# A change to a kernel

A Trainium2 kernel in raw Bass. Each change is traced through the code before it is run; then its result is given, and at the end why.

## The inputs

From the reference program:

~~~python
D_MODEL = 1024
BATCH = 1
SEQ = 512
DEPTH = 1
D_MIX = D_MODEL
D_LRU = D_MIX // 2
LRU_HEADS = 8
LRU_HEAD_DIM = D_LRU // LRU_HEADS
CONV_WIDTH = 4
LRU_C = 8.0
D_GLA = D_MIX - D_LRU
GLA_HEADS = 4
GLA_DV = D_GLA // GLA_HEADS
GLA_DK = GLA_DV // 2
GLA_GATE_RANK = 16
GLA_GATE_NORM = 16.0
GLA_CHUNK = 64
N_GROUPS = 4
EXPERTS_PER_GROUP = 8
N_EXPERTS = N_GROUPS * EXPERTS_PER_GROUP
TOP_K = 2
D_EXPERT = D_MODEL // 2
MOE_BLOCK = 256
D_IN_PROJ = 2 * D_LRU + 2 * GLA_HEADS * GLA_DK + 2 * D_GLA + GLA_GATE_RANK
EPS = 1e-6
NORM_EPS = 1e-6
PLE_DIM = 256
RW_HEADS = 8
RW_HEAD_DIM = 64
RW_WIDTH = RW_HEADS * RW_HEAD_DIM
RW_DECAY_LORA = 64
RW_ICLR_LORA = 64
RW_GATE_LORA = 128
RW_GN_EPS = 64e-5
RW_COLS = 3 * RW_WIDTH + 2 * RW_DECAY_LORA + 2 * RW_ICLR_LORA + RW_GATE_LORA
MLA_HEADS = 8
MLA_NOPE_DIM = 64
MLA_ROPE_DIM = 32
MLA_V_DIM = 64
MLA_QK_DIM = MLA_NOPE_DIM + MLA_ROPE_DIM
MLA_Q_RANK = 256
MLA_KV_RANK = 128
MLA_WIDTH = MLA_HEADS * MLA_V_DIM
Q_BLOCK = 128
def setup_inputs(seed=0):
    out = dict(first_inputs(seed))
    for name, value in second_inputs(seed + 1).items():
        if name != "x":
            out[name + "_2"] = value
    return out
def setup_inputs(seed=0):
    import zlib
    import numpy as np
    out = dict(_drawn_inputs(seed))
    spreads = {}
    factors = {'lru_br': 3.781,
     'gla_ba': 4.517,
     'b_coarse': 4.339,
     'b_fine': 3.286,
     'rw_w2_2': 23.03,
     'rw_a0_2': 3.059,
     'rw_gn_b_2': 22.791,
     'mla_g_qa_2': 7.237,
     'mla_g_kva_2': 2.732,
     'g_ple_2': 20.593,
     'rw_gn_w_2': 4.167}
    for name, (base, spread) in spreads.items():
        noise = np.random.default_rng([zlib.crc32(name.encode()), seed]).standard_normal(out[name].shape)
        drawn = base * np.exp(spread * noise) if base else spread * noise
        out[name] = __import__('jax').numpy.asarray(drawn.astype(out[name].dtype))
    for name, factor in factors.items():
        out[name] = (out[name] * factor).astype(out[name].dtype)
    return out
~~~

## The kernel

This version passes the check below. Parts that the changes do not touch are left out, as marked.

~~~python
import numpy as np
import concourse.bass as bass
from concourse import mybir
F32 = mybir.dt.float32
I32 = mybir.dt.int32
U32 = mybir.dt.uint32
ALU = mybir.AluOpType
ACT = mybir.ActivationFunctionType
AX = mybir.AxisListType.X
P = 128
T = 512
NT = 4
D = 1024
KD = 8
# ... lines 15 to 18 left out
NB = NE + NOV
NR = 9
RW = 2048
# ... lines 22 to 25 left out
class Engine:
    def __init__(self, sem, chain):
        self.sem, self.chain, self.items, self.last = sem, chain, [], None
# ... lines 29 to 35 left out
    def op(self, fn, *waits):
        self.wait(*waits)
        if self.chain:
            self.wait(self.last)
        t = Tok(self.sem)
        self.items.append((fn, t))
        self.last = t
        return t
    def dma(self, fn, lane, *waits):
        self.wait(*waits)
        t = lane.next()
        self.items.append((fn, t))
        return t
# ... lines 49 to 52 left out
    def begin(self, sem, flag):
# ... lines 54 to 59 left out
        self.main = (self.sem, self.last)
        self.sem = sem
        self.sems.append(sem)
    def end(self):
        self.items.append(("end", None))
        self.sem, self.last = self.main
# ... lines 66 to 71 left out
    def emit(self, e):
        own = {id(s) for s in self.sems}
        seen, before, cond = {}, {}, None
        regs, nreg = {}, 0
        def run(items, seen, form):
            for fn, t in items:
                if fn is None:
                    if seen.get(id(t.sem), 0) < t.val:
# ... lines 80 to 117 left out
class Lane:
    def __init__(self, sem):
        self.sem, self.n = sem, 0
    def next(self):
        self.n += 16
        t = Tok(self.sem, self.n)
        t.used = True
        return t
class Bank:
    def __init__(self, t):
        self.t, self.free = t, []
class Slot:
    def __init__(self, view, lane):
        self.view, self.lane, self.free, self.tok = view, lane, [], None
# ... lines 132 to 134 left out
def program(nc, I, out, stop=None):
    dbg = {}
    xbuf = nc.dram_tensor("xbuf", (T, D), F32, kind="Internal").ap()
    ybuf = nc.dram_tensor("ybuf", (NB * CAP, D), F32, kind="Internal").ap()
    top = [0]
# ... lines 140 to 142 left out
    banks = [Bank(t) for t in pst]
    PE = Engine(nc.alloc_semaphore("s_pe"), False)
    V = Engine(nc.alloc_semaphore("s_dve"), True)
    S = Engine(nc.alloc_semaphore("s_act"), True)
    G = Engine(nc.alloc_semaphore("s_pool"), True)
    SP = Engine(nc.alloc_semaphore("s_sp"), False)
    nlane = [0]
    lanes = []
    def lane(end=True):
        nlane[0] += 1
        ln = Lane(nc.alloc_semaphore(f"s_d{nlane[0]}"))
        if end:
            lanes.append(ln)
        return ln
    def alloc(*dims, parts=P):
        n = int(np.prod(dims))
        a = top[0]
        top[0] += n
        assert top[0] <= free_words, (top[0], free_words)
        return view(a, *dims, parts=parts)
# ... lines 163 to 172 left out
    def tt(E, o, a, b, op, *w):
        return E.op(lambda e: e.tensor_tensor(o, a, b, op), *w)
# ... lines 175 to 178 left out
    def stt(o, a, s, b, op0, op1, *w):
        return V.op(lambda e: e.scalar_tensor_tensor(out=o, in0=a, scalar=s, in1=b, op0=op0, op1=op1), *w)
# ... lines 181 to 184 left out
    def rcp(o, a, *w):
        return V.op(lambda e: e.reciprocal(o, a), *w)
    def act(o, a, f, *w, scale=1.0, bias=None, acc=None):
        kw = {}
        if bias is not None:
            kw["bias"] = bias
        if acc is not None:
            kw["accum_out"] = acc
        return S.op(lambda e: e.activation(o, a, f, scale=scale, **kw), *w)
    def mset(E, o, c, *w):
        return E.op(lambda e: e.memset(o, c), *w)
    def mm(o, l, r, start, stop_, *w):
        return PE.op(lambda e: e.matmul(o, l, r, start=start, stop=stop_), *w)
    def mma(o, l, r, start, stop_, *w):
        return PE.op(lambda e: e.matmul(o, l, r, start=start, stop=stop_, skip_group_check=True), *w)
    def tr(o, a, idn, *w):
        return PE.op(lambda e: e.transpose(o, a, idn), *w)
# ... lines 202 to 206 left out
    def barrier():
        last = [E.last for E in (PE, V, S, G)]
        for E in (PE, V, S, G):
            E.wait(*last)
        for b in banks:
            b.free = []
    def finish():
        SP.wait(*[Tok(ln.sem, ln.n) for ln in lanes if ln.n])
        for E in (PE, V, S, G, SP):
            E.number()
        with nc.Block() as block:
            @block.sync
            def _(e):
                SP.emit(e)
            @block.tensor
            def _(e):
                PE.emit(e)
            @block.vector
            def _(e):
                V.emit(e)
            @block.scalar
            def _(e):
                S.emit(e)
            @block.gpsimd
            def _(e):
                G.emit(e)
        return dbg
    slots = [Slot(alloc(RW), lane()) for _ in range(NR)]
    ring_pos = [0]
    def fetch(src, a, b):
        s = slots[ring_pos[0] % NR]
        assert ring_pos[0] < NR or s.free
        ring_pos[0] += 1
        v = s.view[:, 0:a * b].rearrange("p (a b) -> p a b", b=b)
        s.tok = SP.dma(lambda e: e.dma_start(v, src), s.lane, *s.free)
        s.free = []
        return s, v
    def cols(w, c0, n):
        return w[:, c0:c0 + n].rearrange("(j p) n -> p j n", p=P)
    ident = alloc(P)
# ... lines 247 to 259 left out
    epsc, onec, gnc = zcol[:, 0:1], zcol[:, 1:2], zcol[:, 2:3]
# ... lines 261 to 267 left out
    def columns(names, E):
        at, n = {}, 0
        for nm, c in names:
# ... lines 271 to 275 left out
        for nm, c in names:
            tok = E.dma(lambda e, nm=nm, c=c: e.dma_start(rt[at[nm]:at[nm] + c, :], rows(nm, c)), ln)
# ... lines 278 to 286 left out
    SP.wait(t_first)
# ... lines 288 to 290 left out
        x_t.append(S.dma(lambda e, t=t: e.dma_start(x[:, t, :], xr[:, t, :]), l_x[t], t_first))
    C2, turn_c2, _ = columns([("g_mix_2", 8), ("rw_mu_2", 15), ("rw_w0_2", 8), ("rw_a0_2", 8), ("rw_k_k_2", 4),
                        ("rw_k_a_2", 4), ("rw_r_k_2", 4), ("mla_g_qa_2", 2), ("mla_g_kva_2", 1),
                           ("g_ple_2", 8)], G)
    arena0 = None
    ss = alloc(NT)
    rs = alloc(NT)
    gt1 = alloc(D)
    gt2 = alloc(D)
# ... lines 300 to 306 left out
    def stats(junk, *w):
        for t in range(NT):
            act(junk, x[:, t, :], ACT.Square, *w, acc=ss[:, t:t + 1])
        a = act(rs[:, :], ss[:, :], ACT.Sqrt, scale=1.0 / D, bias=epsc)
        return rcp(rs[:, :], rs[:, :], a)
# ... lines 312 to 315 left out
    def turn(dst, src, tsrc, scale, bias, *w):
        for j in range(KD):
# ... lines 318 to 326 left out
            else:
                e = act(dst[:, j, :], b.t[:, :], ACT.Identity, tk, *w, scale=scale[:, j:j + 1],
                        bias=(bias[:, j:j + 1] if bias is not None else 0.0))
# ... lines 330 to 332 left out
    top[0] = arena0
    hT = alloc(KD, T)
# ... lines 335 to 356 left out
        b.free = [e]
# ... lines 358 to 366 left out
        b2.free = [e]
        return e
    def mod_rows(dst, which, b, b2):
        e = mod_row(which, b)
        for n in range(2):
# ... lines 372 to 375 left out
            e2 = tt(V, dst[:, n * 512:(n + 1) * 512], dst[:, n * 512:(n + 1) * 512], b2.t[:, :], ALU.add, tk, t_gt)
            b2.free = [e2]
        return e2
    def proj_T(b, w, c, t_w, *free, src=None, kd=KD, m=P, off=0):
        for k in range(kd):
            tk = mm(b.t[off:off + m, :], w[:, k, c:c + m], (hT if src is None else src)[:, k, :], k == 0, k == kd - 1,
                    *(list(t_w) + list(b.free) + list(free) if k == 0 else []))
        return tk
    top[0] = mark1
# ... lines 385 to 429 left out
    junk = hT.rearrange("p a b -> p (a b)")[:, 0:D]
    S.wait(*x_t)
    V.wait(*x_t)
    t_rs = stats(junk, t_const)
# ... lines 434 to 439 left out
        dbg.update(hT=hT)
# ... lines 441 to 446 left out
        tk = proj_T(banks[i], w, (i % 2) * P, [s.tok, *t_hT])
# ... lines 448 to 452 left out
    for i in range(4):
# ... lines 454 to 457 left out
        b.free = [t1]
# ... lines 459 to 465 left out
        b1, b2 = banks[4 + 2 * (i % 2)], banks[5 + 2 * (i % 2)]
        t1 = mm(b1.t[:, :], WR[:, i, :], xc[:, i, :], True, True, t_xc, t_wr, *b1.free)
        t2 = mm(b2.t[:, :], WI[:, i, :], xc[:, i, :], True, True, *b2.free)
        a1 = act(gr[:, i, :], b1.t[:, :], ACT.Sigmoid, t1, bias=C1["lru_br"][:, i:i + 1])
        a2 = act(gi[:, i, :], b2.t[:, :], ACT.Sigmoid, t2, bias=C1["lru_bi"][:, i:i + 1])
        b1.free, b2.free = [a1], [a2]
# ... lines 472 to 479 left out
        banks[i].free = [t_ge]
# ... lines 481 to 488 left out
        V.op(lambda e, i=i: e.tensor_tensor_scan(xc[:, i, :], gr[:, i, :], gi[:, i, :], 0.0, ALU.mult, ALU.add))
# ... lines 490 to 498 left out
        dbg.update(cat=cat, hT=hT)
        return finish()
    barrier()
    top[0] = mark1
# ... lines 503 to 511 left out
    top[0] = lg_end
    wr = view(arena0 + 8192, KD, 36)
# ... lines 514 to 517 left out
    t_wr2 = S.dma(lambda e: e.dma_start(brow[:, 4:36], I["b_fine"][0].partition_broadcast(P)), l_misc)
# ... lines 519 to 522 left out
    og = [alloc(4, P) for _ in range(2)]
# ... lines 524 to 531 left out
    tk = proj_T(b, wlr, 0, [t_wr], m=16)
    t1 = cp(V, lrT[0:16, :], b.t[0:16, :], tk)
    b.free = [t1]
    for i in range(2):
        b = banks[1 + i]
        tk = mm(b.t[:, :], wa2[0:16, i * P:(i + 1) * P], lrT[0:16, :], True, True, t1)
        t2 = ts(V, ls[:, i, :], b.t[:, :], C1["gla_ba"][:, i:i + 1], None, ALU.add, None, tk)
        b.free = [t2]
    stt(em[:, :, :], ls[:, :, :], -1.0, ls[:, :, :], ALU.mult, ALU.min)
    act(em[:, :, :], em[:, :, :], ACT.Exp, V.last)
    a1 = act(em[:, :, :], em[:, :, :], ACT.Ln, bias=onec)
    stt(ls[:, :, :], ls[:, :, :], 0.0, em[:, :, :], ALU.min, ALU.subtract, a1)
    for i in range(2):
        V.op(lambda e, i=i: e.tensor_tensor_scan(em[:, i, :], rmask, ls[:, i, :], 0.0, ALU.mult, ALU.add))
# ... lines 546 to 551 left out
    sq_, wq = fetch(cols(win, 1024, 256), KD, 256)
# ... lines 553 to 555 left out
        tk = proj_T(b, wq, i * P, [sq_.tok])
        e = stt(qd[:, i, :], b.t[:, :], 0.125, eb[:, i, :], ALU.mult, ALU.mult, tk, t_em)
        b.free = [e]
    sq_.free = [tk]
    for i in range(2):
        b = banks[5 + i]
        tk = proj_T(b, wk, i * P, [sk_.tok])
        tt(V, ki[:, i, :], b.t[:, :], em[:, i, :], ALU.mult, tk, t_ls)
        t_ke = tt(V, ke[:, i, :], b.t[:, :], ls[:, i, :], ALU.mult)
        b.free = [t_ke]
    sk_.free = [tk]
# ... lines 567 to 576 left out
        for s, _ in ws:
# ... lines 578 to 585 left out
        G.dma(lambda e, i=i, n=n: e.dma_start(
            ybuf[(NE + i) * CAP:(NE + i + n) * CAP, :].rearrange("(t p) d -> p t d", p=P), x[:, 0:n, :]), l_z, t_gg)
# ... lines 588 to 590 left out
    for t in range(NT):
        b = banks[3 + t % 2]
        for i in range(2):
            tk = tr(b.t[:, i * P:(i + 1) * P], ke[:, i, t * P:(t + 1) * P], ident, t_ke, *(b.free if i == 0 else []))
        t_kt = act(ket[:, t, :], b.t[:, 0:256], ACT.Copy, tk)
        b.free = [t_kt]
    t_st = mset(V, st[:, 0, :, :], 0.0)
    for c in range(7):
# ... lines 599 to 604 left out
        for i in range(2):
            t_st = stt(st[:, c + 1, i, :], st[:, c, i, :], eb[:, i, c * 64 + 63:c * 64 + 64],
                       b.t[:, i * P:(i + 1) * P], ALU.mult, ALU.add, tk)
        b.free = [t_st]
    tog = {}
    ggh = gg.rearrange("p t (i q e) -> p t q i e", q=2, e=P)
    for t in range(NT):
        sTt, ogt = sT[t % 2], og[t % 2]
# ... lines 613 to 622 left out
        for q in range(2):
# ... lines 624 to 633 left out
            a1 = act(ogt[:, 2 * q:2 * q + 2, :], b.t[:, 0:256].rearrange("p (h c) -> p h c", c=P), ACT.Copy, tk, *war)
# ... lines 635 to 637 left out
        a2 = act(hst[:, 1, :], hst[:, 0, :], ACT.Sqrt, V.last, scale=1.0 / P, bias=epsc)
        rcp(hst[:, 1, :], hst[:, 1, :], a2)
# ... lines 640 to 643 left out
        for h in range(4):
            tk = tr(b.t[:, h * P:(h + 1) * P], ogt[:, 2 * (h % 2) + h // 2, :], ident, t1, *(b.free if h == 0 else []))
        tog[t] = tk
        t_cat = act(cat[:, 4:8, t * P:(t + 1) * P], b.t[:, :].rearrange("p (h c) -> p h c", c=P), ACT.Copy, tk)
        b.free = [t_cat]
    t_catv = V.last
    V.wait(t_zf)
    h2T = view(arena0, KD, T)
    h2 = view(mark1 + 4096, NT, D)
    xnb = [st.rearrange("p c i e -> p (c i e)")[:, i * D:(i + 1) * D] for i in range(2)]
# ... lines 654 to 660 stand in the diff
            b = banks[n]
            for k in range(KD):
                tk = mm(b.t[:, 0:256], cat[:, k, t * P:(t + 1) * P], w[:, k, :], k == 0, k == KD - 1, s.tok, t_cat, t_catv,
                        *(b.free if k == 0 else []))
            s.free = [tk]
            e = tt(V, tmp[n % 2][:, 0:256], b.t[:, 0:256], gt1[:, n * 256:(n + 1) * 256], ALU.mult, tk)
            b.free = [e]
            e = tt(V, x[:, t, n * 256:(n + 1) * 256], x[:, t, n * 256:(n + 1) * 256], tmp[n % 2][:, 0:256], ALU.add)
        act(xnb[t % 2], x[:, t, :], ACT.Square, e, *f_xnb.get(t - 2, []), acc=ss[:, t:t + 1])
        a = act(rs[:, t:t + 1], ss[:, t:t + 1], ACT.Sqrt, scale=1.0 / D, bias=epsc)
        r = rcp(rs[:, t:t + 1], rs[:, t:t + 1], a)
        t_xnb[t] = act(xnb[t % 2], x[:, t, :], ACT.Copy, r, scale=rs[:, t:t + 1])
    def mix_turn(t):
        for n in range(2):
            b = banks[4 + n]
            for j in range(4):
                tk = tr(b.t[:, j * P:(j + 1) * P], xnb[t % 2][:, (4 * n + j) * P:(4 * n + j + 1) * P], ident, t_xnb[t],
                        *(b.free if j == 0 else []))
            o = h2T[:, 4 * n:4 * n + 4, t * P:(t + 1) * P]
            e = tt(V, o, b.t[:, :].rearrange("p (a b) -> p a b", b=P),
                   bc(modc[:, 3, 4 * n:4 * n + 4].unsqueeze(2), [P, 4, P]), ALU.mult, tk)
            b.free = [e]
# ... lines 683 to 690 stand in the diff
            a = act(h2[:, t, n * 512:(n + 1) * 512], b.t[:, :], ACT.Copy, tk)
            b.free = [a]
        t_h2.append(a)
    for t in range(NT + 2):
        if t < NT:
            mix_out(t)
# ... lines 697 to 700 left out
    l_sc = lane()
    t_hb = G.dma(lambda e: e.dma_start(xbuf.rearrange("(t p) d -> p t d", p=P), h2[:, :, :]), l_sc, *t_h2)
    if stop == "mix1":
        dbg.update(x=x, cat=cat)
        return finish()
    barrier()
    top[0] = arena0 + 8192 + (KD + 1) * 36
# ... lines 708 to 735 left out
    src = alloc(NB).bitcast(U32)
    moe_end = top[0]
# ... lines 738 to 741 left out
    ohs = alloc(8, P)
    ohb = alloc(8, NB)
    G.op(lambda e: e.iota(io4, [[1, 4]], base=0, channel_multiplier=0, allow_small_or_imprecise_dtypes=True))
    G.op(lambda e: e.iota(io32, [[1, NE]], base=0, channel_multiplier=0, allow_small_or_imprecise_dtypes=True))
# ... lines 746 to 756 stand in the diff
    co, fi = lgt[:, :, 0:4], lgt[:, :, 4:36].rearrange("p t (g e) -> p t e g", g=4)
    cmx, csm, gid, pg, dl, el = (sm[:, i, :] for i in range(6))
    cex = sm[:, 6:10, :].rearrange("p a b -> p (a b)").rearrange("p (t g) -> p t g", g=4)
    ctm = sm[:, 10:14, :].rearrange("p a b -> p (a b)").rearrange("p (t g) -> p t g", g=4)
# ... lines 761 to 764 left out
    a1 = act(ctm, cex, ACT.Exp, V.last)
    red(csm, ctm, ALU.add, a1)
    rcp(pg, csm)
    ts(V, ctm, cex, 0.0, -16.0, ALU.is_equal, ALU.mult)
    tt(V, ctm, ctm, bc(io4.unsqueeze(1), [P, NT, 4]), ALU.add, t_io)
# ... lines 770 to 776 left out
        V.op(lambda e, t=t: e.max(m8[:, t, :], f8[:, t, :]))
        V.op(lambda e, t=t: e.max_index(i8[:, t, :], m8[:, t, :], f8[:, t, :]))
    tt(V, dl, m8[:, :, 1], m8[:, :, 0], ALU.subtract)
    a1 = act(el, dl, ACT.Exp, V.last)
    ts(V, dl, el, 1.0, None, ALU.add, None, a1)
    rcp(dl, dl)
    tt(V, wts[:, 0, :], dl, pg, ALU.mult)
    tt(V, wts[:, 1, :], wts[:, 0, :], el, ALU.mult)
    for k, Mk in ((0, M1), (1, M2)):
        cp(V, rk[:, k, :], i8[:, :, k])
        stt(rk[:, k, :], gid, 8.0, rk[:, k, :], ALU.mult, ALU.add)
# ... lines 788 to 790 left out
    for t in range(NT + 1):
        for u in range(min(t + 1, NT)):
            tk = mm(b.t[:, t * NE:(t + 1) * NE], ltri if u == t else ones, M12[:, u, :], u == 0, u == min(t, NT - 1), t_M,
# ... lines 794 to 797 left out
    b.free = [e]
    ts(V, xe, c_, float(CAP), None, ALU.is_gt, None)
    for i in range(2, T // CAP):
        stt(xe, c_, float(i * CAP), xe, ALU.is_gt, ALU.add)
# ... lines 802 to 804 left out
    for k, Mk in ((0, M1), (1, M2)):
# ... lines 806 to 816 left out
        for i in range(2, T // CAP):
            stt(f_, r, float(i * CAP), f_, ALU.is_ge, ALU.add)
# ... lines 819 to 830 left out
    b.free = [t_src]
# ... lines 832 to 843 left out
        dbg.update(dsf=dsf, wts=wts)
        return finish()
    barrier()
    top[0] = arena0
# ... lines 848 to 853 left out
    top[0] = moe_end
# ... lines 855 to 913 left out
        s.tok = G.dma(lambda e: e.indirect_dma_start(
            s.view, None, m.rearrange("r (h c) -> (r h) c", c=RW),
            bass.IndirectOffsetOnAxis(ov2[n][:, blk - NE:blk - NE + 1], 0)), s.lane, t_any, *s.free)
        s.free = []
# ... lines 918 to 943 left out
        a1 = pair(S, blk, gated(512), gated(256), tg, *f_hs.get(blk - 2, []))
        B_g.free = [a1]
        e = pair(V, blk, upped(512), upped(256), a1, tk, *f_hh.get(blk - 2, []))
        B_u.free = [e]
# ... lines 948 to 962 left out
        B_h.free = [e]
# ... lines 964 to 1005 left out
    barrier()
    for E, nm in zip(four, ("pe", "dve", "act", "pool")):
        E.wait(t_any, t_zf)
        E.begin(nc.alloc_semaphore(f"s_ov_{nm}"), anyov[0:1, 0:1])
# ... lines 1010 to 1014 left out
    barrier()
    top[0] = arena0
    hT = alloc(KD, T)
    yml = alloc(4, T)
    keep = top[0]
    top[0] = moe_end
# ... lines 1021 to 1023 left out
    acc = [alloc(D) for _ in range(2)]
# ... lines 1025 to 1027 left out
    junk = alloc(D)
# ... lines 1029 to 1038 left out
        a1 = act(ac, ys[t % 2][0], ACT.Copy, ty[0], f_acc.get(t - 2), scale=wts[:, 0, t:t + 1])
# ... lines 1040 to 1045 left out
        a1 = act(rs2[:, n, t:t + 1], ss2[:, n, t:t + 1], ACT.Sqrt, scale=1.0 / D, bias=epsc)
# ... lines 1047 to 1052 left out
        a1 = act(xn[:, t, :], x[:, t, :], ACT.Copy, r, scale=rs2[:, 1, t:t + 1])
# ... lines 1054 to 1070 left out
        dbg.update(x=x)
        return finish()
    l_sx = lane()
    yx = ybuf[0:T, :].rearrange("(t p) d -> p t d", p=P)
    t_spill = SP.dma(lambda e: e.dma_start(yx, x[:, :, :]), l_sx, t_x2[NT - 1])
    if stop == "h2":
        dbg.update(hT=hT)
        return finish()
    barrier()
    top[0] = keep
    w2in = I["w_in_2"][0]
# ... lines 1082 to 1124 left out
        a1 = act(o, o, ACT.Sin, V.last)
# ... lines 1126 to 1142 left out
        a1 = act(cqs[:, i, :], cq[:, i, :], ACT.Square, e)
        b.free = [e]
# ... lines 1145 to 1147 left out
    b2 = banks[4]
    t2 = mm(b2.t[:, :], ones, cqs[:, 2, :], True, True)
    act(crs[:, 0, :], b.t[:, :], ACT.Sqrt, t1, scale=1.0 / 256, bias=epsc)
    a1 = act(crs[:, 1, :], b2.t[:, :], ACT.Sqrt, t2, scale=1.0 / 128, bias=epsc)
    b.free = b2.free = [a1]
# ... lines 1153 to 1156 left out
    sq_, wq = fetch(I["mla_w_qup_2"][0].rearrange("(j p) n -> p j n", p=P), 2, 768)
# ... lines 1158 to 1162 left out
    b, b2 = banks[5], banks[6]
# ... lines 1164 to 1166 left out
    b.free = b2.free = [e]
    for h in range(8):
        t_kr = cp(G, kT[R, h, :], krp[R, :], e)
    for h in range(8):
        b, b2 = banks[2 * (h % 3)], banks[2 * (h % 3) + 1]
# ... lines 1172 to 1175 left out
        a1 = act(qT[0:64, h, :], b.t[0:64, :], ACT.Copy, t1)
        t_q = rope(qT[R, h, :], b.t[R, :], b2.t[R, :], t1, t2, rt[h % 2][R, :])
        b.free, b2.free = [a1, t_q], [t_q]
        t_qa = a1
    sq_.free = [t2, t_wqr]
# ... lines 1181 to 1184 left out
        b.free = [t_k]
# ... lines 1186 to 1190 left out
        b.free = [t_vm]
    skv.free = [t1]
    barrier()
    SCALE = 96.0 ** -0.5
    top[0] = keep
# ... lines 1196 to 1203 left out
        tk = mm(b.t[:, :], qT[0:96, h, t * P:(t + 1) * P], kT[0:96, h, :], True, True, *b.free)
# ... lines 1205 to 1207 left out
        a1 = act(pr[u % 4], b.t[:, :], ACT.Exp, e, *f_pr.get(u - 4, []), scale=SCALE, bias=c[:, 1, :], acc=c[:, 2, :])
        b.free = [a1]
# ... lines 1210 to 1220 left out
        a1 = act(pT[u % 2][:, :, :], b.t[:, :].rearrange("p (a b) -> p a b", b=P), ACT.Copy, tk, *f_pT.get(u - 2, []))
        b.free = [a1]
# ... lines 1223 to 1245 left out
        dbg.update(yml=yml)
        return finish()
    V.wait(t_spill)
    S.wait(t_spill)
    G.wait(t_spill)
    barrier()
    top[0] = keep
# ... lines 1253 to 1264 left out
    id2 = alloc(64)
# ... lines 1266 to 1278 left out
    for n, nm in ((0, "rw_gn_w_2"), (1, "rw_gn_b_2")):
# ... lines 1280 to 1322 left out
        tk = proj_T(b, w, (i % 2) * P, [s.tok])
        s.free = [tk]
        a1 = act(up[i % 2][:, 1:T + 1], b.t[:, :], ACT.Copy, tk, t_up0, *f_up.get(i - 2, []))
        a2 = act(u1[i % 2], b.t[:, :], ACT.Copy, scale=muc[:, 0, i:i + 1])
        b.free = [a2]
# ... lines 1328 to 1338 left out
        a1 = act(o, kk[:, i, :], ACT.Square, V.last, *f_up.get(13 + i % 2, []))
        tk = mm(b.t[:, :], bdf, o, True, True, a1, t_mk, *b.free)
        a1 = act(o, b.t[:, :], ACT.Sqrt, tk)
        b.free = [a1]
# ... lines 1343 to 1358 left out
        dbg.update(rT=rT, kk=kk, lw=lw, Vp=Vp)
        return finish()
    barrier()
    top[0] = passes
# ... lines 1363 to 1381 left out
        r.S = Sst if d == 0 else alloc(4, 64)
        r.banks, r.nb = banks[4 * d:4 * d + 4], 0
# ... lines 1384 to 1394 left out
    def pair_mm(o, l, r, start, stop_, *w):
        for p in range(2):
            q = slice(p * 64, p * 64 + 64)
            tk = mma(o[q], l[q], r[q], start, stop_, *w)
        return tk
    t_of = {}
    def half_pass(r, d, hf, first):
# ... lines 1402 to 1406 left out
        tok = slice(hf * 256, hf * 256 + 256)
# ... lines 1408 to 1410 left out
        for dst, lo, ws, bias in ((t1_, 0, w2s, "rw_w0_2"), (Bt, 1, a2s, "rw_a0_2")):
            for n in range(2):
# ... lines 1413 to 1416 left out
                for i in (2 * n, 2 * n + 1):
                    a2 = act(dst[:, i, :], b.t[:, (i % 2) * 256:(i % 2) * 256 + 256], ACT.Sigmoid, tk, *used,
                             bias=C2[bias][:, d * 4 + i:d * 4 + i + 1])
# ... lines 1420 to 1434 left out
        a1 = act(Kt[:, :, :], c_in[:, :, :], ACT.Exp, scale=KAPPA)
        yield
        last = 63 if d == 0 else 0
# ... lines 1438 to 1449 left out
        def products(dst, l, rr_, mask, *w):
            for n in range(2):
# ... lines 1452 to 1459 left out
                src = b.t[:, :].rearrange("p (u s) -> p u s", s=64)
# ... lines 1461 to 1490 left out
        b.free = [e]
# ... lines 1492 to 1520 left out
        for _ in range(3):
            yield
        for lv in (4, 5):
# ... lines 1524 to 1533 left out
            for n in range(2):
# ... lines 1535 to 1538 left out
                if lv < 5:
                    b2 = bank()
# ... lines 1541 to 1554 left out
        free = (V.last, PE.last)
        for _ in products(LakT, Kt, At, mS, *free):
            yield
        for _ in products(LrbT, Bt, Rt, mI, *free):
            yield
        for t_L in products(LrkT, Kt, Rt, mI, *free):
            yield
# ... lines 1562 to 1564 left out
        for n, cl in enumerate(range(4) if d == 0 else range(3, -1, -1)):
# ... lines 1566 to 1568 left out
            def quad(b, l, rr, first_, *w):
                for h in range(4):
                    tk = pair_mm(b.t[:, h * 64:h * 64 + 64], l(h), rr(h), first_ and h == 0, False,
# ... lines 1572 to 1577 left out
            yield
# ... lines 1579 to 1584 left out
            yield
# ... lines 1586 to 1592 left out
            if first:
                e = act(oo, bo.t[:, 0:256], ACT.Copy, tko)
# ... lines 1595 to 1598 left out
            yield
        r.t_S = t_S
    def direction(d):
        for n, hf in enumerate((0, 1) if d == 0 else (1, 0)):
            yield from half_pass(streams[d], d, hf, n == 0)
    runs = [direction(0), direction(1)]
    for _ in range(LAG):
        next(runs[0])
    while runs:
        for g in list(runs):
            if next(g, 0) == 0:
                runs.remove(g)
    for s in spare:
        s.free = [PE.last, V.last, S.last]
    barrier()
    if stop == "rwscan":
        dbg.update(Of=Of)
        return finish()
    top[0] = passes
    og = alloc(32, 64)
    sq = alloc(32, 64)
    yrw = alloc(4, T)
    gst = alloc(4, 32)
# ... lines 1622 to 1627 stand in the diff
    tt(V, sq[:, :, :], og[:, :, :], og[:, :, :], ALU.mult)
    red(gst[:, 1, :], sq[:, :, :], ALU.add)
    a1 = act(gst[:, 2, :], gst[:, 1, :], ACT.Sqrt, V.last, scale=1.0 / 64, bias=gnc)
    rcp(gst[:, 2, :], gst[:, 2, :], a1)
    tt(V, og[:, :, :], og[:, :, :], b32(gst[:, 2, :]), ALU.mult)
    ogc = og.rearrange("p (c h) v -> p c (h v)", h=4)
    sqc = sq.rearrange("p (c h) v -> p c (h v)", h=4)
    gwf = gwb.rearrange("p n h v -> p n (h v)")
    tt(V, ogc, ogc, bc(gwf[:, 0, :].unsqueeze(1), [P, 8, 256]), ALU.mult)
# ... lines 1637 to 1642 stand in the diff
        f = (c % 2) * 256
        for p in range(2):
            q = slice(p * 64, p * 64 + 64)
            tk = mma(b.t[q, f:f + 256].rearrange("p (h v) -> p h v", v=64), lw[:, 2, c * 64:c * 64 + 64], g2v[:, p, :, :],
# ... lines 1647 to 1701 stand in the diff
    NS = NT * P
    UN = NT * 8
    h3 = alloc(NT, D)
    skT = alloc(16, P)
    h3T = [alloc(KD, P) for _ in range(2)]
# ... lines 1707 to 1713 stand in the diff
    W1 = alloc(16, 16)
    sc = alloc(2, 16)
    ix = alloc(2, 16).bitcast(U32)
    ixf = alloc(2, 16)
    tmp = alloc(256)
# ... lines 1719 to 1724 left out
    idx = [alloc(P).bitcast(U32) for _ in range(2)]
    gate = [alloc(8, 16) for _ in range(2)]
    dot = [alloc(GS) for _ in range(2)]
    wgt = [alloc(GS) for _ in range(2)]
# ... lines 1729 to 1753 stand in the diff
        t, h = divmod(m, 8)
        hx = h3T[t % 2]
        if h == 0:
            ev = []
# ... lines 1758 to 1764 stand in the diff
                b.free = [ev[-1]]
            t_hT[t] = ev
        s, w = wq[h]
        b = banks[4]
        for c in range(2):
            for k in range(KD):
                tk = mm(b.t[:, c * P:(c + 1) * P], w[:, k, c * P:(c + 1) * P], hx[:, k, :], k == 0, k == KD - 1, s.tok, *t_hT[t],
                        *(b.free if c + k == 0 else []))
        f_hT[t] = tk
        if t == NT - 1:
            s.free = [tk]
        q = qh[m % 2]
        a1 = act(q[:, :, :], b.t[:, 0:256].rearrange("p (c n) -> p c n", n=P), ACT.Copy, tk, f_qh.get(m - 2))
        b.free = [a1]
        b = banks[5]
        for c in range(2):
            tk = mm(b.t[:, c * P:(c + 1) * P], q[:, c, :], skT[:, 2 * h + c, :], True, True, a1, t_skT,
                    *(b.free if c == 0 else []))
        f_qh[m] = tk
        t_sS[m] = act(sS[m % NSU][:, :, :], b.t[:, 0:256].rearrange("p (c n) -> p c n", n=P), ACT.Copy, tk, f_sS.get(m - NSU))
        b.free = [t_sS[m]]
    def top16(vals, ids, src, *w):
        n = src.shape[1]
        V.op(lambda e: e.max(vals[:, 0:8], src), *w)
        V.op(lambda e: e.max_index(ids[:, 0:8], vals[:, 0:8], src))
        V.op(lambda e: e.match_replace(tmp[:, 0:n], vals[:, 0:8], src, NEG))
        V.op(lambda e: e.max(vals[:, 8:16], tmp[:, 0:n]))
        return V.op(lambda e: e.max_index(ids[:, 8:16], vals[:, 8:16], tmp[:, 0:n]))
    def choose(m):
        t, h = divmod(m, 8)
        sv = sS[m % NSU]
        gt_ = gate[t % 2][:, h, :]
        wf = W1.rearrange("p a b -> p (a b)")
        st = {}
        def keys(c):
            f_sS[m] = top16(sc[:, c, :], ix[:, c, :], sv[:, c, :], t_sS[m])
        def cands():
            cp(V, ixf[:, :, :], ix[:, :, :])
            tt(V, W1[:, :, :], bc(sc[:, 0, :].unsqueeze(2), [P, 16, 16]), bc(sc[:, 1, :].unsqueeze(1), [P, 16, 16]), ALU.add)
        def best():
            top16(tp, ps, wf)
            e = ts(V, gt_, tp, tp[:, 0:1], None, ALU.subtract, None, *f_gate.get(t - 2, []))
            st["e"] = act(gt_, gt_, ACT.Exp, e, acc=gsm)
        def places():
            V.op(lambda e: e.tensor_scalar(pq[:, 0, :], ps, 4, None, ALU.logical_shift_right))
            V.op(lambda e: e.tensor_scalar(pq[:, 1, :], ps, 15, None, ALU.bitwise_and))
            cp(V, pqf[:, :, :], pq[:, :, :])
        def pick(c):
            tt(V, W1[:, :, :], bc(pqf[:, c, :].unsqueeze(2), [P, 16, 16]), bc(io16.unsqueeze(1), [P, 16, 16]), ALU.is_equal, t_io)
            tt(V, W1[:, :, :], W1[:, :, :], bc(ixf[:, c, :].unsqueeze(1), [P, 16, 16]), ALU.mult)
            red(g12[:, c, :], W1[:, :, :], ALU.add)
        def ids():
            stt(g12[:, 0, :], g12[:, 0, :], 128.0, g12[:, 1, :], ALU.mult, ALU.add)
            t_idx[m] = cp(V, idx[t % 2][:, h * 16:h * 16 + 16], g12[:, 0, :], *f_idx.get(t - 2, []))
# ... lines 1819 to 1829 stand in the diff
    ple = {}
    def ple_load():
        ple["w"] = [fetch(cols(I["w_ple_gate_2"][0], n * 256, 256), KD, 256) for n in range(4)]
        ple["p"] = fetch(I["w_ple_proj_2"][0].rearrange("(j p) n -> p j n", p=P), 2, D)
        sa, sb, sd = (wq[h][0] for h in (5, 6, 7))
        ple["hT"] = sa.view[:, 0:D].rearrange("p (a b) -> p a b", b=P)
        ple["xn"] = sa.view[:, D:2 * D]
        ple["pT"] = sb.view[:, 0:D].rearrange("p (a b) -> p a b", b=T)
        gf = sb.view[:, D:2 * D]
        pin = sd.view[:, 0:D].rearrange("p (a b) -> p a b", b=256)
        ple["sg"] = [sd.view[:, D + i * 256:D + i * 256 + 256] for i in range(2)]
        ple["gf"] = gf
        fr = sa.free + sb.free + sd.free
        S.dma(lambda e: e.dma_start(pin[:, :, :], I["p_2"][0, 0].rearrange("(t p) d -> p t d", p=P)), l_p, *fr)
        ple["t"] = S.dma(lambda e: e.dma_start(gf, I["g_final_2"].partition_broadcast(P)), l_p)
        ple["pin"], ple["fr"] = pin, fr
    def ple_p():
        for j in range(2):
            b = banks[6 + j]
            for t in range(NT):
                tk = tr(b.t[:, t * P:(t + 1) * P], ple["pin"][:, t, j * P:(j + 1) * P], ident, ple["t"],
                        *(b.free if t == 0 else []))
            ple["t_pT"] = act(ple["pT"][:, j, :], b.t[:, :], ACT.Copy, tk)
            b.free = [ple["t_pT"]]
    t_acc = {}
    def tile_stats(t, *w):
        act(ple["junk"], x[:, t, :], ACT.Square, *w, acc=ssp[:, t:t + 1])
        a = act(rsp[:, t:t + 1], ssp[:, t:t + 1], ACT.Sqrt, scale=1.0 / D, bias=epsc)
        return rcp(rsp[:, t:t + 1], rsp[:, t:t + 1], a)
    l_o = lane()
    nple = [0]
    def ple_tile(t):
        ple["junk"] = ple["xn"]
        tile_stats(t, t_acc[t], *ple["fr"], PE.last)
        t_xn = ts(V, ple["xn"], x[:, t, :], rsp[:, t:t + 1], None, ALU.mult, None)
        yield
        ev = []
        for n in range(2):
            b = banks[6 + n]
            for j in range(4):
                tk = tr(b.t[:, j * P:(j + 1) * P], ple["xn"][:, (4 * n + j) * P:(4 * n + j + 1) * P], ident, t_xn,
                        *(b.free if j == 0 else []))
            ev.append((b, tk))
        yield
        hv = ple["hT"]
        for n, (b, tk) in enumerate(ev):
# ... lines 1876 to 1878 left out
        yield
        for n in range(4):
# ... lines 1881 to 1883 left out
            sg = ple["sg"][nple[0] % 2]
            nple[0] += 1
            for k in range(KD):
                tk = mm(b.t[:, 0:256], hv[:, k, :], w[:, k, :], k == 0, k == KD - 1, s.tok, t_h, *(b.free if k == 0 else []))
            for k in range(2):
                tk2 = mm(b.t[:, 256:512], ple["pT"][:, k, t * P:(t + 1) * P], wp[:, k, n * 256:(n + 1) * 256], k == 0, k == 1,
                         sp_.tok, ple["t_pT"])
            yield
            a1 = act(sg, b.t[:, 0:256], ACT.Sigmoid, tk2, V.last)
            e = tt(V, sg, sg, b.t[:, 256:512], ALU.mult, a1)
            b.free = [e]
            o = x[:, t, n * 256:(n + 1) * 256]
            e = tt(V, o, o, sg, ALU.add)
            yield
        tile_stats(t, e, PE.last)
        e = stt(x[:, t, :], x[:, t, :], rsp[:, t:t + 1], ple["gf"], ALU.mult, ALU.mult, ple["t"])
        SP.dma(lambda e: e.dma_start(out[0].rearrange("(t p) d -> p t d", p=P)[:, t, :], x[:, t, :]), l_o, e)
# ... lines 1901 to 1909 stand in the diff
            ub[n % NU], None, I["peer_u_2"][0], bass.IndirectOffsetOnAxis(idx[t % 2][:, k:k + 1], 0)), l_u[n % NU],
            t_idx[n // 16], *f_u[n - NU])
    def gather_v(n):
        t, k = divmod(n, P)
        t_v[n] = G.dma(lambda e: e.indirect_dma_start(
            vb[n % NV], None, I["peer_v_2"][0], bass.IndirectOffsetOnAxis(idx[t % 2][:, k:k + 1], 0)), l_v[n % NV],
            t_idx[n // 16], *f_v[n - NV])
        f_idx[t] = [t_v[n]]
    todo = []
    acts = {}
    plan = None
# ... lines 1921 to 1926 stand in the diff
        for t in range(NT):
            yield from ple_tile(t)
    for g in range(NS // GS + 1):
        if g == PLE0:
# ... lines 1931 to 1933 left out
        next(during, None)
        if g % 2 == 0 and g // 2 + NSU < UN:
            scores(g // 2 + NSU)
        if g:
            for i in range(GS):
                n = (g - 1) * GS + i
                t, k = divmod(n, P)
                for m in range(2):
                    b = banks[2 * (t % 2) + m]
                    t_y = mm(b.t[:, :], dg[n % 14], vb[n % NV][:, m * 512:(m + 1) * 512], k == 0, k == P - 1, acts[n],
                             t_v[n], *(b.free if k == 0 else []))
                f_v[n] = [t_y]
# ... lines 1946 to 1952 stand in the diff
                n = g * GS + i
                e = V.op(lambda e, n=n, i=i, t=t, d_=d_: e.tensor_tensor_reduce(
# ... lines 1955 to 1961 stand in the diff
                    next(during, None)
            a1 = act(w_, d_, ACT.Gelu, e, *f_wgt.get(g - 2, []))
            f_dot[g] = [a1]
            k0 = g * GS % P
            e = tt(V, w_, w_, gate[t % 2].rearrange("p h k -> p (h k)")[:, k0:k0 + GS], ALU.mult, a1, t_gate[g // 2])
            f_gate[t] = [e]
            for i in range(GS):
                n = g * GS + i
                a1 = act(dg[n % 14], ident, ACT.Copy, e, *f_dg.get(n - 14, []), scale=w_[:, i:i + 1])
                acts[n] = a1
            f_wgt[g] = [a1]
# ... lines 1973 to 1979 stand in the diff
            for m in range(2):
                b = banks[2 * (t % 2) + m]
                o = x[:, t, m * 512:(m + 1) * 512]
                e = tt(V, o, o, b.t[:, :], ALU.add, t_y)
                b.free = [e]
            t_acc[t] = e
        next(during, None)
    for _ in plan:
        pass
    return finish()
_INS = [
# ... lines 1991 to 1994 left out
    "mla_w_qup_2", "mla_g_kva_2", "mla_w_kvup_2", "w_br_rwkv_2", "w_br_mla_2", "w_out_2", "g_ffn_2",
    "peer_w_q_2", "peer_sub_keys_2", "peer_u_2", "peer_v_2", "g_ple_2", "w_ple_gate_2", "w_ple_proj_2",
    "g_final_2",
]
def build(inputs, stop=None):
# ... lines 2000 to 2002 left out
    for name in _INS:
        a = np.ascontiguousarray(inputs[name])
        arrays[f"in_{name}"] = a
        aps[name] = nc.dram_tensor(f"in_{name}", a.shape, mybir.dt.from_np(a.dtype), kind="ExternalInput").ap()
    arrays["rope_inv"] = rope_frequencies()
    aps["rope_inv"] = nc.dram_tensor("rope_inv", (1, 32), F32, kind="ExternalInput").ap()
    out = nc.dram_tensor("out_0", (1, T, D), F32, kind="ExternalOutput").ap()
    dbg = program(nc, aps, out, stop)
    return nc, arrays, dbg
def kernel(**inputs):
    from concourse.bass_utils import run_bass_kernel_spmd as run
    nc, arrays, _ = build(inputs)
    r = run(nc, [arrays], core_ids=[0])
    return r.results[0]["out_0"]
~~~

## The check

Each version is built for the chip and then run in the instruction-level simulator with its race detector on. The run must end, and the outputs must be finite and agree with the reference within bounds. A version can fail by a data race, a semaphore race, a deadlock, NaN or inf, wrong values, a read of memory that it has not written, or a refusal by the build. The simulator fills memory that was never written with NaN and refuses most reads of bytes that still belong to an earlier tile. The race detector takes semaphore waits and drains, with what follows from them, as order. Queue order serves between TensorE's matmuls and transposes, except in the row-tile case below; on another engine it does not order a compute instruction's write after an earlier compute instruction's read, whatever the distance. It also counts as data races, when nothing orders them, two engines on one PSUM bank and 32-partition quadrant, reads included; two matmuls from different row tiles of one tiling mode into one bank and quadrant; and two Pool instructions in which different Q7 cores both read or both write the same 16 partitions, the cores being counted from each operand's start partition. A wait on an engine's compute instruction covers its earlier compute instructions. Most reads of SBUF or PSUM bytes last written under another tensor's name are refused, padding included.

## Change 1, to the kernel above

~~~diff
--- before.py
+++ after.py
@@ -654,7 +654,7 @@
     tmp = [sT[0].rearrange("p a b -> p (a b)"), sT[1].rearrange("p a b -> p (a b)")]
     wo = [fetch(cols(I["w_out"][0], n * 256, 256), KD, 256) for n in range(4)]
     t_xt, t_xnb, t_h2c, t_h2 = {}, {}, {}, []
-    f_xnb = {}
+    f_xnb, lg_tok = {}, []
     def mix_out(t):
         for n in range(4):
             s, w = wo[n]
@@ -683,8 +683,12 @@
             t_h2c[t] = tt(V, o, o, bc(modc[:, 2, 4 * n:4 * n + 4].unsqueeze(2), [P, 4, P]), ALU.add)
         f_xnb[t] = [tk]
     def mix_back(t):
+        for k in range(KD):
+            t_lg = mm(banks[7].t[:, t * 36:(t + 1) * 36], h2T[:, k, t * P:(t + 1) * P], wr[:, k, :], k == 0, k == KD - 1,
+                      t_wr2, t_h2c[t], *(banks[7].free if t + k == 0 else []))
+        lg_tok.append(t_lg)
         for n in range(2):
-            b = banks[6 + n]
+            b = banks[6]
             for j in range(4):
                 tk = tr(b.t[:, j * P:(j + 1) * P], h2T[:, 4 * n + j, t * P:(t + 1) * P], ident, t_h2c[t],
                         *(b.free if j == 0 else []))
@@ -746,11 +750,8 @@
     G.op(lambda e: e.iota(ioov, [[1, 8]], base=0, channel_multiplier=0, allow_small_or_imprecise_dtypes=True))
     G.op(lambda e: e.iota(iop, [[1, P]], base=0, channel_multiplier=0, allow_small_or_imprecise_dtypes=True))
     t_io = G.op(lambda e: e.iota(pio, [[0, 1]], base=0, channel_multiplier=1, allow_small_or_imprecise_dtypes=True))
-    b = banks[0]
-    for t in range(NT):
-        for k in range(KD):
-            tk = mm(b.t[:, t * 36:(t + 1) * 36], h2T[:, k, t * P:(t + 1) * P], wr[:, k, :], k == 0, k == KD - 1,
-                    t_wr2, *(b.free if t + k == 0 else []))
+    b = banks[7]
+    tk = lg_tok[-1]
     e = tt(V, lgt[:, :, :], b.t[:, 0:NT * 36].rearrange("p (t n) -> p t n", n=36), bc(brow.unsqueeze(1), [P, NT, 36]),
            ALU.add, tk, t_wr2)
     b.free = [e]
@@ -1622,6 +1623,36 @@
     Ov = Of.rearrange("p c h v -> p (c h) v")
     def b32(col):
         return bc(col.unsqueeze(2), [P, 32, 64])
+    mrg = alloc(KD, T)
+    sg = [alloc(T) for _ in range(2)]
+    mt = [alloc(T) for _ in range(2)]
+    def branch(q, nm, src, add):
+        for n in range(KD):
+            if n % 4 == 0:
+                wb, wbv = fetch(cols(I[nm][0], n * P, 512), 4, 512)
+            if n % 2 == 0:
+                wg, wgv = fetch(cols(w2in, 2336 + q * D + n * P, 256), KD, 256)
+            b, b2 = banks[4 + 2 * (n % 2)], banks[5 + 2 * (n % 2)]
+            tk = proj_T(b, wgv, (n % 2) * P, [wg.tok])
+            wg.free = [tk]
+            a1 = act(sg[n % 2], b.t[:, :], ACT.Sigmoid, tk, f_sg.get(n % 2))
+            b.free = [a1]
+            tk = proj_T(b2, wbv, (n % 4) * P, [wb.tok, t_yrw] if add else [wb.tok], src=src, kd=4)
+            wb.free = [tk]
+            if add:
+                e = tt(V, mt[n % 2], sg[n % 2], b2.t[:, :], ALU.mult, tk, a1)
+                f_sg[n % 2] = e
+                e2 = tt(V, mrg[:, n, :], mrg[:, n, :], mt[n % 2], ALU.add)
+                t_mrg.append(e2)
+            else:
+                e = tt(V, mrg[:, n, :], sg[n % 2], b2.t[:, :], ALU.mult, tk, a1)
+                f_sg[n % 2] = e
+            b2.free = [e]
+            yield
+    f_sg, t_mrg = {}, []
+    first_half = branch(1, "w_br_mla_2", yml, False)
+    for _ in range(2):
+        next(first_half)
     red(gst[:, 0, :], Ov, ALU.add)
     ts(V, gst[:, 0, :], gst[:, 0, :], 1.0 / 64, None, ALU.mult, None)
     tt(V, og[:, :, :], Ov, b32(gst[:, 0, :]), ALU.subtract)
@@ -1637,6 +1668,8 @@
     tt(V, ogc, ogc, bc(gwf[:, 1, :].unsqueeze(1), [P, 8, 256]), ALU.add)
     tt(V, sq[:, :, :], Vp.rearrange("p c h v -> p (c h) v"), b32(bon.rearrange("p c h -> p (c h)")), ALU.mult)
     t_o = tt(V, og[:, :, :], og[:, :, :], sq[:, :, :], ALU.add)
+    for _ in first_half:
+        pass
     g2v = g2s.rearrange("p (h q v) -> p q h v", q=2, v=64)
     for c in range(8):
         b = banks[(c // 2) % 2]
@@ -1647,55 +1680,22 @@
                      True, True, *(b.free if c % 2 == 0 and p == 0 else []))
         if c % 2:
             o = og[:, (c - 1) * 4:(c + 1) * 4, :].rearrange("p u v -> p (u v)")
-            e = tt(V, o, o, b.t[:, :], ALU.mult, tk)
+            e = t_gated = tt(V, o, o, b.t[:, :], ALU.mult, tk)
             b.free = [e]
     for h in range(4):
-        b = banks[2 + h]
+        b = banks[h]
         for c in range(8):
-            tk = pair_mm(b.t[:, c * 64:c * 64 + 64], og[:, c * 4 + h, :], id2, True, True, e)
+            tk = pair_mm(b.t[:, c * 64:c * 64 + 64], og[:, c * 4 + h, :], id2, True, True, e, *(b.free if c == 0 else []))
         t_yrw = act(yrw[:, h, :], b.t[:, :], ACT.Copy, tk)
         b.free = [t_yrw]
     if stop == "rwkv":
         dbg.update(yrw=yrw)
         return finish()
-    barrier()
-    top[0] = top[0]
-    mrg = alloc(KD, T)
-    sg = [alloc(T) for _ in range(2)]
-    mt = [alloc(T) for _ in range(2)]
     l_rx = lane()
-    t_rx = SP.dma(lambda e: e.dma_start(x[:, :, :], yx), l_rx, V.last, t_spill)
-    for n in range(KD):
-        if n % 4 == 0:
-            wb = [fetch(cols(I[nm][0], n * P, 512), 4, 512) for nm in ("w_br_rwkv_2", "w_br_mla_2")]
-        if n % 2 == 0:
-            wg_ = [fetch(cols(w2in, 2336 + q * D + n * P, 256), KD, 256) for q in range(2)]
-        for q in range(2):
-            b, b2 = banks[2 * q + (n % 2) * 4], banks[2 * q + 1 + (n % 2) * 4]
-            tk = proj_T(b, wg_[q][1], (n % 2) * P, [wg_[q][0].tok])
-            wg_[q][0].free = [tk]
-            a1 = act(sg[q], b.t[:, :], ACT.Sigmoid, tk, V.last)
-            b.free = [a1]
-            s, w = wb[q]
-            tk = proj_T(b2, w, (n % 4) * P, [s.tok], src=(yrw, yml)[q], kd=4)
-            s.free = [tk]
-            e = tt(V, mt[q], sg[q], b2.t[:, :], ALU.mult, tk, a1)
-            b2.free = [e]
-        t_mrg = tt(V, mrg[:, n, :], mt[0], mt[1], ALU.add)
-    for n in range(4):
-        s, w = fetch(cols(I["w_out_2"][0], n * 256, 256), KD, 256)
-        for t in range(NT):
-            b = banks[t]
-            for k in range(KD):
-                tk = mm(b.t[:, 0:256], mrg[:, k, t * P:(t + 1) * P], w[:, k, :], k == 0, k == KD - 1, s.tok, t_mrg,
-                        *(b.free if k == 0 else []))
-            e = tt(V, x[:, t, n * 256:(n + 1) * 256], x[:, t, n * 256:(n + 1) * 256], b.t[:, 0:256], ALU.add, tk, t_rx)
-            b.free = [e]
-        s.free = [tk]
-    if stop == "mix2":
-        dbg.update(x=x, hT=hT, yml=yml, yrw=yrw, mrg=mrg)
-        return finish()
-    barrier()
+    t_rx = SP.dma(lambda e: e.dma_start(x[:, :, :], yx), l_rx, t_o, t_gated, t_spill)
+    for _ in branch(0, "w_br_rwkv_2", yrw, True):
+        pass
+    t_hdone = PE.last
     top[0] = arena0
     GS, NU, NV, NSU = 8, 8, 9, 6
     NG = P // GS
@@ -1707,7 +1707,7 @@
     sS = [alloc(2, P) for _ in range(NSU)]
     dg = [alloc(P) for _ in range(14)]
     ub = [alloc(D) for _ in range(NU)]
-    vslot = slots[(ring_pos[0] + 8) % NR]
+    vslot = slots[(ring_pos[0] + 3) % NR]
     vb = [alloc(D) for _ in range(6)] + [vslot.view[:, 0:D], vslot.view[:, D:2 * D], gt1]
     skn = mem[0:P, top[0] - 8 * D:top[0] - 6 * D].rearrange("p (a b) -> p a b", b=P)
     qh = [alloc(2, P) for _ in range(2)]
@@ -1729,25 +1729,39 @@
     io16 = alloc(16)
     ssp = alloc(NT)
     rsp = alloc(NT)
-    g3, junk = gt1, gt2
     l_u = [lane() for _ in range(NU)]
     l_v = [lane() for _ in range(NV)]
+    NEG = -3.0e38
+    g3, junk = gt1, gt2
     l_p = lane()
-    NEG = -3.0e38
-    t_io = G.op(lambda e: e.iota(io16, [[1, 16]], base=0, channel_multiplier=0, allow_small_or_imprecise_dtypes=True))
-    S.dma(lambda e: e.dma_start(g3, I["g_ffn_2"][0].partition_broadcast(P)), l_p)
-    t_sk = S.dma(lambda e: e.dma_start(skn[:, :, :], I["peer_sub_keys_2"][0].rearrange("h c k d -> k (h c) d")), l_p)
-    wq = [fetch(cols(I["peer_w_q_2"][0], h * 256, 256), KD, 256) for h in range(8)]
-    ring_pos[0] += 1
-    t_rs = stats(junk)
-    for t in range(NT):
-        t_h3 = stt(h3[:, t, :], x[:, t, :], rs[:, t:t + 1], g3, ALU.mult, ALU.mult, t_sk, t_rs)
-    for n in range(4):
-        b = banks[n]
-        for j in range(4):
-            tk_sk = tr(b.t[:, j * P:(j + 1) * P], skn[:, 4 * n + j, :], ident, t_sk)
-        t_skT = act(skT[:, 4 * n:4 * n + 4, :], b.t[:, :].rearrange("p (a b) -> p a b", b=P), ACT.Copy, tk_sk)
-        b.free = [t_skT]
+    t_io = G.op(lambda e: e.iota(io16, [[1, 16]], base=0, channel_multiplier=0, allow_small_or_imprecise_dtypes=True), *t_mrg)
+    t_g3 = S.dma(lambda e: e.dma_start(g3, I["g_ffn_2"][0].partition_broadcast(P)), l_p, t_gated)
+    t_sk = S.dma(lambda e: e.dma_start(skn[:, :, :], I["peer_sub_keys_2"][0].rearrange("h c k d -> k (h c) d")), l_p, t_hdone)
+    wo = [fetch(cols(I["w_out_2"][0], n * 256, 256), KD, 256) for n in range(4)]
+    wq = [fetch(cols(I["peer_w_q_2"][0], h * 256, 256), KD, 256) for h in range(5)]
+    t_h3 = {}
+    def mix_out(t):
+        for n in range(4):
+            s, w = wo[n]
+            b = banks[n]
+            for k in range(KD):
+                tk = mm(b.t[:, 0:256], mrg[:, k, t * P:(t + 1) * P], w[:, k, :], k == 0, k == KD - 1, s.tok, *t_mrg,
+                        *(b.free if k == 0 else []))
+            s.free = [tk]
+            e = tt(V, x[:, t, n * 256:(n + 1) * 256], x[:, t, n * 256:(n + 1) * 256], b.t[:, 0:256], ALU.add, tk, t_rx)
+            b.free = [e]
+        act(junk, x[:, t, :], ACT.Square, e, t_gated, acc=ss[:, t:t + 1])
+        a = act(rs[:, t:t + 1], ss[:, t:t + 1], ACT.Sqrt, scale=1.0 / D, bias=epsc)
+        r = rcp(rs[:, t:t + 1], rs[:, t:t + 1], a)
+        t_h3[t] = stt(h3[:, t, :], x[:, t, :], rs[:, t:t + 1], g3, ALU.mult, ALU.mult, t_g3, r, t_hdone)
+    def turn_keys():
+        for n in range(4):
+            b = banks[6 + n % 2]
+            for j in range(4):
+                tk = tr(b.t[:, j * P:(j + 1) * P], skn[:, 4 * n + j, :], ident, t_sk, *(b.free if j == 0 else []))
+            t = act(skT[:, 4 * n:4 * n + 4, :], b.t[:, :].rearrange("p (a b) -> p a b", b=P), ACT.Copy, tk)
+            b.free = [t]
+        return tk, t
     t_hT, f_hT, f_qh, t_sS, f_sS = {}, {}, {}, {}, {}
     t_idx, t_gate, f_idx, f_gate = {}, {}, {}, {}
     def scores(m):
@@ -1758,7 +1772,7 @@
             for n in range(2):
                 b = banks[6 + n]
                 for j in range(4):
-                    tk = tr(b.t[:, j * P:(j + 1) * P], h3[:, t, (4 * n + j) * P:(4 * n + j + 1) * P], ident, t_h3,
+                    tk = tr(b.t[:, j * P:(j + 1) * P], h3[:, t, (4 * n + j) * P:(4 * n + j + 1) * P], ident, t_h3[t],
                             *(b.free if j == 0 else []))
                 ev.append(act(hx[:, 4 * n:4 * n + 4, :], b.t[:, :].rearrange("p (a b) -> p a b", b=P), ACT.Copy, tk,
                               f_hT.get(t - 2)))
@@ -1819,11 +1833,21 @@
             rcp(gsm, gsm, st["e"])
             t_gate[m] = ts(V, gt_, gt_, gsm, None, ALU.mult, None)
         return [lambda: keys(0), lambda: keys(1), cands, best, places, lambda: pick(0), lambda: pick(1), ids]
-    for m in range(NSU):
+    mix_out(0)
+    tk_sk, t_skT = turn_keys()
+    mix_out(1)
+    scores(0)
+    for f in choose(0):
+        f()
+    mix_out(2)
+    scores(1)
+    mix_out(3)
+    t_mixed = PE.last
+    wq += [fetch(cols(I["peer_w_q_2"][0], h * 256, 256), KD, 256) for h in range(5, 8)]
+    f_vs = vslot.free
+    ring_pos[0] += 1
+    for m in range(2, NSU):
         scores(m)
-    for m in range(2):
-        for f in choose(m):
-            f()
     if stop == "topk":
         dbg.update(idx=idx[0], gate=gate[0])
         return finish()
@@ -1901,9 +1925,9 @@
         yield
     t_u, t_v, f_u, f_v, f_dot, f_wgt, f_dg = {}, {}, {}, {}, {}, {}, {}
     for i in range(NU):
-        f_u[i - NU] = [tk_sk]
+        f_u[i - NU] = [tk_sk, *t_mrg]
     for i in range(NV):
-        f_v[i - NV] = [t_h3]
+        f_v[i - NV] = [t_mixed, *(f_vs if i in (6, 7) else []), *(t_h3.values() if i == 8 else [])]
     def gather_u(n):
         t, k = divmod(n, P)
         t_u[n] = G.dma(lambda e: e.indirect_dma_start(
@@ -1921,6 +1945,8 @@
     PLE0 = 2 * (UN - NSU)
     for n in range(GS):
         gather_u(n)
+    for n in range(GS):
+        gather_v(n)
     def ple_all():
         ple_p()
         yield
@@ -1946,7 +1972,11 @@
                 f_dg[n] = [t_y]
         if g < NS // GS:
             t = g * GS // P
-            if g % 2 == 0 and g // 2 + 2 < UN:
+            if g == 0:
+                todo = choose(1)
+            elif g == 1:
+                todo = choose(2)
+            elif g % 2 == 0 and g // 2 + 2 < UN:
                 todo = choose(g // 2 + 2)
             d_, w_ = dot[g % 2], wgt[g % 2]
             for i in range(GS):
@@ -1955,7 +1985,7 @@
                     out=junk, in0=ub[n % NU], in1=h3[:, t, :], scale=1.0, scalar=0.0, op0=ALU.mult, op1=ALU.add,
                     accum_out=d_[:, i:i + 1]), t_u[n], *f_dot.get(g - 2, []))
                 f_u[n] = [e]
-                if todo and i % 2:
+                if todo and (i % 2 or g < 2):
                     todo.pop(0)()
                 if i == GS // 2:
                     next(during, None)
@@ -1973,7 +2003,7 @@
             if (g + 1) * GS < NS:
                 for i in range(GS):
                     gather_u((g + 1) * GS + i)
-            for i in range(GS):
+            for i in range(GS if g else 0):
                 gather_v(g * GS + i)
         if g and g % NG == 0:
             t = g // NG - 1
~~~

### Trace

**Step 1. Inventory, in diff order.**
- `f_xnb, lg_tok`: a new Python list.
- `mix_back`: router logits move into `banks[7]`, columns t*36; both transposes now use `banks[6]`.
- Router: the `banks[0]` loop goes, and the result is read from `banks[7]`.
- `branch`: `mrg`, `sg`, `mt` are allocated early; banks 4 to 7; two steps run before the group norm and the rest before gating.
- Gating: `t_gated` is named; `yrw` products move to banks 0 to 3 with `b.free`.
- A barrier, the interleaved loop and the w_out loop go. `t_rx` now waits `t_o, t_gated, t_spill`.
- A second barrier before PEER goes; `vslot` index changes from +8 to +3.
- PEER prologue: `t_io`, `t_g3`, `t_sk` get explicit waits; new `wo`, `wq` (5 then 3), `mix_out`, `turn_keys`.
- `t_h3` becomes per tile; `f_u`, `f_v`, first `gather_v` calls and the `todo` schedule change.

**Step 2. Logits in bank 7.** Is each start flag safe? For t=0 the eight matmuls write columns 0:36, for t=1 36:72, for t=3 108:144. Start clears bits of the bank, not data, and every group ends before the next begins on PE, so earlier columns keep their sums. The first matmul waits `banks[7].free`. It reads h2T after `t_h2c[t]`, the n=1 write on the chained V engine. The later `tt` takes `lg_tok[-1]`, t=3, and PE matmuls complete in order. Bank 6 is used twice per t, and the n=1 transpose waits the copy through `b.free`. Sound.

**Step 3. `branch(1)`.** n=0 uses banks 4 and 5, n=1 banks 6 and 7, n=2 banks 4 and 5 again; `proj_T` adds `b.free` at k=0. `sg[0]` is rewritten at n=2 after `f_sg[0]`, the V multiply. At n=0 `f_sg.get(0)` is None, which existing calls such as `f_acc.get(t - 2)` also pass. `t_yrw` is evaluated only when `add` is true. Gating uses banks 0 and 1, disjoint from 4 to 7. The h loop waits `e`, still the last gated multiply, and the bank's free token. `mrg` lies above `passes`; the placement of Of, Vp and lw is in lines left out, so overlap with them is not decided here.

**Step 4. `branch(0)`.** `e2` adds into `mrg[:, n, :]` on V, chained after the earlier write. `t_mrg` collects eight tokens, and `mix_out` matmuls wait all of them. The reload of x waits `t_gated`, which follows all eight gating products on PE. That is the V instruction which `V.last` named before.

**Step 5. Ring.** Number the fetches from the first in `branch(1)`: f0 to f5, then f6 to f11 in `branch(0)`. f9 reuses f0's slot, freed at n=3 of `branch(1)`. With R the position after f11, `wo` takes R to R+3 and five `wq` take R+4 to R+8. The final three take R+9 to R+11, the slots of wo[0..2], freed in `mix_out(3)`. `vslot` is R+3, wo[3]'s slot; `ring_pos[0] += 1` skips R+12, the same slot. `ple_load` then takes R+13 to R+17, the slots of wq[0..4], leaving 5, 6, 7 for its views. The counts agree.

**Step 6. Memory reused without the barrier.** `h3` replaces `hT`: the stt waits `t_hdone`, PE's last `branch(0)` matmul. `skT` replaces `yml`: its copies wait transposes that wait `t_sk`, itself issued after `t_hdone`. `skn` occupies ub[6] and ub[7], and `f_u` holds `tk_sk`. Could `skn`, or small buffers written by `choose(0)`, overlap `mrg` before `mix_out(3)` reads it? The address of `passes` is left out, so that stays open without counting as a fault.

**Step 7. The `l_p` lane.** Two DMAs share one semaphore:
`t_g3 = S.dma(... g3 ...), l_p, t_gated)` and `t_sk = S.dma(... skn ...), l_p, t_hdone)`.
`Lane.next` gives 16 to the first and 32 to the second. The old code waited only `t_sk`, value 32, which needs both transfers complete. The new stt in `mix_out` waits `t_g3, r, t_hdone`, thus `l_p` at 16. Can `skn` increments meet that wait?

S issues g3 after `t_gated`, waits `t_hdone`, and issues `skn` without waiting on `l_p`. `t_hdone` depends on PE, fetches, sigmoids and V frees; none of those reads g3 or waits `l_p`. `dma` does not add a chain wait either. So both can be in flight: for instance g3 contributes 10 and `skn` 6, giving 16 with g3 incomplete.

The Trainium skill's DMA page says completion is not FIFO per issuing engine, and warns that two in-flight DMAs sharing a semaphore can satisfy an intermediate wait early.

**Step 8. Does another wait in the consumer close it?** Before the first stt, V waits for `t_rx`, matmul tokens and `a` from S. `a` is the Sqrt, queued on S after both DMA triggers, but a trigger being issued is not completion. PE's wait for 32 is in `turn_keys`, emitted after `mix_out(0)`, and V's stt of t=0 does not depend on it. The wait at 16 therefore stands alone. This is a semaphore race in the ordering graph, even if g3 usually lands first. If 16 is met early, gt1 could also be read while it is being written.

**Step 9. Gathers and schedule.** At g=0, eight `todo` entries are popped, finishing `choose(1)`, so `t_idx[1]` exists before `gather_u(16)` at g=1. g=1 finishes `choose(2)`; g=2 starts `choose(3)`. Middle trip g=4: `scores(8)` needs `f_sS[2]`, set at g=1. The initial `gather_v(0..7)` finds keys -9 to -2, and g=0 skips its repetition. `gather_v(8)` at g=1 finds key -1, with `t_h3.values()` protecting gt1. At the last g no index exceeds the arrays. All waits point at instructions issued earlier, so no cycle appears.

**Step 10. Weighing.** Bank use, the ring and the top-k schedule hold. The placement around `passes` cannot be checked. The fault met is `t_g3` at 16 on a lane whose next DMA may already be incrementing: no printed wait separates g3's completion from `skn`'s issue. The detector is expected to report a semaphore race at the first h3 stt, before any wrong number is compared.

Verdict before the run: it fails with a semaphore race (chance of passing: 9 in 100).

### Result

The version failed with a semaphore race.

~~~text
SemaphoreRace: DVE (I-16444) waits for semaphore $180 s_d72 >= 16, which can be met by Activation (I-22522) (incremented it to 16) and also by Activation (I-22524) (incremented it to 32): on hardware the wait may pass after either.
~~~

## Trying a fix

Step 7 found this: DVE's wait on `s_d72` >= 16 is `t_g3` on lane `l_p`; Activation's I-22522 is the `g3` load reaching 16, I-22524 the `skn` load reaching 32. The repair gives `skn` a separate lane, without delaying either load.

~~~diff
--- before.py
+++ after.py
@@ -1735,7 +1735,8 @@
     g3, junk = gt1, gt2
     l_p = lane()
+    l_sk = lane()
     t_io = G.op(lambda e: e.iota(io16, [[1, 16]], base=0, channel_multiplier=0, allow_small_or_imprecise_dtypes=True), *t_mrg)
     t_g3 = S.dma(lambda e: e.dma_start(g3, I["g_ffn_2"][0].partition_broadcast(P)), l_p, t_gated)
-    t_sk = S.dma(lambda e: e.dma_start(skn[:, :, :], I["peer_sub_keys_2"][0].rearrange("h c k d -> k (h c) d")), l_p, t_hdone)
+    t_sk = S.dma(lambda e: e.dma_start(skn[:, :, :], I["peer_sub_keys_2"][0].rearrange("h c k d -> k (h c) d")), l_sk, t_hdone)
     wo = [fetch(cols(I["w_out_2"][0], n * 256, 256), KD, 256) for n in range(4)]
     wq = [fetch(cols(I["peer_w_q_2"][0], h * 256, 256), KD, 256) for h in range(5)]
~~~

Only `g3` can now bring `l_p` to 16 before the first `h3` write. `ple_load` raises it to 32 and 48, but its waits follow score matmuls that depend on `t_h3`, and `ple["t"]` counts all three loads. One more semaphore should fit. The remaining risk is an overlap around the unprinted address of `passes`, with `mrg`, `sg` or `mt` under new PEER buffers, which the first fault may have hidden. Chance of passing: 80 in 100.

The patched version passed the check.

The run confirms that giving `skn` its own lane removes the race and that the feared overlap around `passes` brings no fault in the check; the patched version was not run on a chip. The patch cures the fault: `l_p` at 16 now stands for the `g3` load alone. It gives up no overlap and no part of the change, at the cost of one more semaphore. The printed lines show no other place to mend.

## Why change 1 failed

The deciding rule is in the Trainium skill's DMA page: a DMA counts up to 16 engines that finish independently, and two in-flight DMAs sharing a semaphore can satisfy a wait before the earlier has landed. Before the change the stt waited for `t_sk`, the lane's full total, which needs both transfers. A chip could therefore multiply by a partly loaded g3; that is not run. The harm depends on timing: S issues both DMAs only after the last sigmoid of `branch(0)`, so once g3 is issued, only what remains of PE's last four matmuls can hold `skn` back.

The trace in hindsight. Steps 7 and 8 decided it, and both hold: the wait stands alone, since the Sqrt on S proves only that the DMAs were issued. The ring count in step 5, the `choose` pops and the gather keys in step 9 recount correctly. The split "g3 contributes 10 and `skn` 6" is an illustration, not run. Steps 3 and 6 left open whether `mrg` overlaps buffers placed by lines left out; the patched version passed the simulator with the same placement, which settles those doubts for the check.

To carry over. When a change splits one wait on a shared DMA lane into waits per transfer, check that each later DMA on that lane is ordered after the wait, or after the transfers that the wait counts; a wait for the lane's full total was safe where the smaller one is not.
